# A change to a kernel

A Trainium2 kernel in raw Bass. Each change is traced through the code before it is run; then its result is given, and at the end why.

## The inputs

From the reference program:

~~~python
D_MODEL = 1024
BATCH = 1
SEQ = 1024
DEPTH = 1
N_META = 16
ATT_HEADS = 8
ATT_KV_HEADS = 2
ATT_GROUP = ATT_HEADS // ATT_KV_HEADS
HEAD_DIM = 64
WINDOW = 128
BLOCK = 128
RWKV_HEADS = 8
RWKV_HEAD_DIM = 64
RWKV_DIM = RWKV_HEADS * RWKV_HEAD_DIM
DECAY_LORA = 64
AAA_LORA = 64
GATE_LORA = 128
LN_X_EPS = 64e-5
N_BRANCH = 2
ATT_Q = ATT_HEADS * HEAD_DIM
ATT_KV = ATT_KV_HEADS * HEAD_DIM
ATT_COLS = ATT_Q + 2 * ATT_KV
RWKV_COLS = 3 * RWKV_DIM + DECAY_LORA + AAA_LORA + GATE_LORA
GATE_COLS = N_BRANCH * D_MODEL
IN_COLS = ATT_COLS + RWKV_COLS + GATE_COLS
N_GROUPS = 4
EXPERTS_PER_GROUP = 8
N_EXPERTS = N_GROUPS * EXPERTS_PER_GROUP
TOP_K = 2
D_EXPERT = 256
MOE_BLOCK = 128
NORM_EPS = 1e-6
kernel_name = "hybrid_swa_rwkv7_hiermoe_block"
_drawn_inputs = setup_inputs
def setup_inputs(seed: int = 0) -> dict:
    key = jax.random.key(seed)
    ks = jax.random.split(key, 32)
    L, D = DEPTH, D_MODEL
    nrm = lambda k, shape, s: jax.random.normal(k, shape, jnp.float32) * s
    return {
        "x": nrm(ks[0], (BATCH, SEQ, D), 1.0),
        "meta_tokens": nrm(ks[1], (N_META, D), 1.0),
        "norm_mix_g": 1.0 + nrm(ks[2], (L, D), 0.05),
        "w_in": nrm(ks[3], (L, D, IN_COLS), D ** -0.5),
        "shift_mu": jax.random.uniform(ks[4], (L, RWKV_COLS), jnp.float32),
        "w0": jax.random.uniform(ks[5], (L, RWKV_DIM), jnp.float32, minval=-6.0, maxval=-1.0),
        "w_decay_up": nrm(ks[6], (L, DECAY_LORA, RWKV_DIM), DECAY_LORA ** -0.5),
        "a0": nrm(ks[7], (L, RWKV_DIM), 0.5),
        "w_aaa_up": nrm(ks[8], (L, AAA_LORA, RWKV_DIM), 0.5 * AAA_LORA ** -0.5),
        "w_gate_up": nrm(ks[9], (L, GATE_LORA, RWKV_DIM), GATE_LORA ** -0.5),
        "k_k": 0.85 + nrm(ks[10], (L, RWKV_DIM), 0.1),
        "k_a": 1.0 + nrm(ks[11], (L, RWKV_DIM), 0.1),
        "r_k": nrm(ks[12], (L, RWKV_HEADS, RWKV_HEAD_DIM), 0.1),
        "ln_x_g": 1.0 + nrm(ks[13], (L, RWKV_DIM), 0.1),
        "ln_x_b": nrm(ks[14], (L, RWKV_DIM), 0.01),
        "attn_sinks": nrm(ks[15], (L, ATT_HEADS), 1.0),
        "w_o_attn": nrm(ks[16], (L, ATT_Q, D), ATT_Q ** -0.5),
        "w_o_rwkv": nrm(ks[17], (L, RWKV_DIM, D), RWKV_DIM ** -0.5),
        "w_out": nrm(ks[18], (L, D, D), D ** -0.5),
        "norm_ffn_g": 1.0 + nrm(ks[19], (L, D), 0.05),
        "w_grp": nrm(ks[20], (L, D, N_GROUPS), D ** -0.5),
        "b_grp": nrm(ks[21], (L, N_GROUPS), 0.01),
        "w_exp": nrm(ks[22], (L, D, N_EXPERTS), D ** -0.5),
        "b_exp": nrm(ks[23], (L, N_EXPERTS), 0.01),
        "e_gate": nrm(ks[24], (L, N_EXPERTS, D, D_EXPERT), D ** -0.5),
        "e_up": nrm(ks[25], (L, N_EXPERTS, D, D_EXPERT), D ** -0.5),
        "e_down": nrm(ks[26], (L, N_EXPERTS, D_EXPERT, D), D_EXPERT ** -0.5),
        "norm_final_g": 1.0 + nrm(ks[27], (D,), 0.05),
    }
def setup_inputs(seed=0):
    import zlib
    import numpy as np
    out = dict(_drawn_inputs(seed))
    spreads = {}
    factors = {'ln_x_b': 5.476, 'attn_sinks': 2.701, 'b_grp': 28.641, 'b_exp': 4.253}
    for name, (base, spread) in spreads.items():
        noise = np.random.default_rng([zlib.crc32(name.encode()), seed]).standard_normal(out[name].shape)
        drawn = base * np.exp(spread * noise) if base else spread * noise
        out[name] = __import__('jax').numpy.asarray(drawn.astype(out[name].dtype))
    for name, factor in factors.items():
        out[name] = (out[name] * factor).astype(out[name].dtype)
    return out
~~~

## The kernel

This version passes the check below. Parts that the changes do not touch are left out, as marked.

~~~python
from contextlib import ExitStack
import numpy as np
import concourse.bass as bass
from concourse import mybir
F32 = mybir.dt.float32
I32 = mybir.dt.int32
U32 = mybir.dt.uint32
U8 = mybir.dt.uint8
ACT = mybir.ActivationFunctionType
ALU = mybir.AluOpType
AX = mybir.AxisListType
P = 128
D = 1024
KD = D // P
SEQ = 1024
META = 16
NB = SEQ // P
# ... lines 18 to 31 left out
CH_Q, CH_K, CH_V, CH_RR, CH_RK, CH_RV, CH_WA, CH_G, CHUNKS = 0, 4, 5, 6, 10, 14, 18, 19, 20
CH_MIX = CH_RK
GATE0 = CHUNKS * P
EPS = 1e-6
LN_EPS = 64e-5
DECAY = float(np.exp(-0.5))
E = 32
# ... lines 39 to 41 left out
TOPK = 2
BLOCKS = -(-(SEQ * TOPK + E * (P - 1)) // P)
# ... lines 44 to 46 left out
def constants():
    i = np.arange(P)
    row, col = i[:, None], i[None, :]
# ... lines 50 to 77 left out
class Chain:
    def __init__(self, eng, sem, base=0):
        self.eng, self.sem, self.base, self.n = eng, sem, base, 0
    def add(self, ins):
        self.n += 1
        return ins.then_inc(self.sem, 1)
    def join(self):
        self.eng.wait_ge(self.sem, self.base + self.n)
# ... lines 86 to 88 left out
def norm_and_turn(nc, sems, t, d):
    loaded, xa, xb, squared, scaled, turned, taken, own = sems(
# ... lines 91 to 93 left out
    with ExitStack() as ctx:
        sb = lambda n, s, dt=F32: ctx.enter_context(nc.sbuf_tensor(n, s, dt))
# ... lines 96 to 98 left out
        sq = sb("sq", [P, D])
        ssq = sb("ssq", [P, NB + 1])
        rstd = sb("rstd", [P, NB + 1])
        xs = sb("xs", [P, 2, D])
        ps = ctx.enter_context(nc.psum_tensor("turn_ps", [P, 2, KD, P], F32))
        ident, xnT = t["ident"], t["xnT"]
        block = ctx.enter_context(nc.Block())
# ... lines 106 to 113 left out
        def _(sp):
            xv = d["x"].rearrange("b (n p) d -> p (b n) d", p=P)
            sp.dma_start(xmeta[:, :], d["meta_tokens"][:, :]).then_inc(xa, 16)
            sp.dma_start(xall[:, 0:PER], xv[:, 0:PER]).then_inc(xa, 16)
            sp.dma_start(gmix[:, :], d["norm_mix_g"].rearrange("l (c p) -> p (l c)", p=P), allow_slow_non_contiguous=True).then_inc(loaded, 16)
            sp.dma_start(ident[:, :], d["c_ident"]).then_inc(loaded, 16)
            sp.dma_start(xall[:, PER:], xv[:, PER:]).then_inc(xb, 16)
            for half in range(2):
                load_w_in(sp, t, d, half, half * t["w_cols"])
            sp.wait_ge(taken, 4 + 2 * (NB + 1))
            sp.dma_start(d["xn_spill"].rearrange("p (c j) -> p c j", c=KD), xnT[:, :, META:T]).then_inc(t["spilled"], 16)
        @block.scalar
        def _(act):
            act.wait_ge(own, 2)
            for g in range(GROUPS):
                act.wait_ge(xb if g else xa, 16 if g else 32)
                for rows, src, _, n, _ in tiles(act, g):
                    act.wait_ge(squared, n + 1)
                    act.activation(sq[0:rows, :], src, ACT.Square, accum_out=ssq[0:rows, bass.ds(n, 1)]).then_inc(squared, 1)
                cols = slice(0 if g == 0 else 1 + g * PER, 1 + (g + 1) * PER)
                act.wait_ge(own, 2 + 3 * g + 1)
                act.activation(rstd[:, cols], ssq[:, cols], ACT.Sqrt).then_inc(own, 1)
# ... lines 136 to 146 left out
        def _(v):
# ... lines 148 to 152 left out
            for g in range(GROUPS):
                cols = slice(0 if g == 0 else 1 + g * PER, 1 + (g + 1) * PER)
                v.wait_ge(squared, 1 + 1 + (g + 1) * PER)
                v.tensor_scalar(ssq[:, cols], ssq[:, cols], 1.0 / D, EPS, ALU.mult, ALU.add).then_inc(own, 1)
                v.wait_ge(own, 2 + 3 * g + 2)
                v.reciprocal(rstd[:, cols], rstd[:, cols]).then_inc(own, 1)
                v.wait_ge(own, 2 + 3 * g + 3)
# ... lines 160 to 170 left out
        def _(pe):
            pe.sem_inc(turned, 2)
            pe.sem_inc(taken, 4)
            pe.wait_ge(loaded, 32)
            for g in range(GROUPS):
                for rows, _, _, n, u in tiles(pe, g):
                    pe.wait_ge(scaled, n + 2)
                    pe.wait_ge(taken, 2 * n + 2)
                    for c in range(KD):
                        last = pe.transpose(ps[:, u, c, 0:rows], xs[0:rows, u, c * P:(c + 1) * P], ident[0:rows, 0:rows])
                    last.then_inc(turned, 1)
def load_w_in(sp, t, d, half, col):
    wv = d["w_in"].rearrange("l (c p) n -> p (l c) n", p=P)
    sp.dma_start(t["w_in_sb"][:, half], wv[:, :, bass.ds(col, t["w_cols"])]).then_inc(t["w_in_loaded"][half], 16)
def project(nc, sems, t, d):
    mm, ev, sh, used, own, mus = sems("p_mm", "p_ev", "p_sh", "p_used", "p_own", "p_mu")
    wl, wl2 = t["w_in_loaded"]
    CPL = t["w_cols"] // P
    STEPS = CHUNKS // (2 * CPL)
    with ExitStack() as ctx:
        sb = lambda n, s, dt=F32: ctx.enter_context(nc.sbuf_tensor(n, s, dt))
# ... lines 192 to 197 left out
        block = ctx.enter_context(nc.Block())
        @block.sync
        def _(sp):
            sp.dma_start(mu[:, CH_RR:CHUNKS], d["shift_mu"].rearrange("l (c p) -> p (l c)", p=P), allow_slow_non_contiguous=True).then_inc(mus, 16)
            with sp.Fori(1, STEPS) as i:
                for half in range(2):
                    sp.wait_ge(mm, (i - 1) * 2 * CPL + (half + 1) * CPL)
                    load_w_in(sp, t, d, half, i * (2 * CPL * P) + half * CPL * P)
            sp.wait_ge(t["spilled"], 16)
        @block.tensor
        def _(pe):
            with pe.Fori(0, STEPS) as i:
                for half in range(2):
                    pe.wait_ge(wl2 if half else wl, (i + 1) * 16)
                    for c in range(CPL):
                        n = half * CPL + c
                        pe.wait_ge(ev, i * (2 * CPL) + n + 1)
                        for g in range(NGROUPS):
                            for k in range(KD):
                                last = pe.matmul(ps[:, n % 2, g, 0:GROUP], w[:, half, k, c * P:(c + 1) * P],
                                                 xnT[:, k, g * GROUP:(g + 1) * GROUP], start=(k == 0), stop=(k == KD - 1))
                        last.then_inc(mm, 1)
        @block.scalar
        def _(act):
            act.sem_inc(ev, 2)
            with act.Fori(0, STEPS) as i:
                for n in range(2 * CPL):
                    act.wait_ge(mm, i * (2 * CPL) + n + 1)
                    act.wait_ge(sh, i * (2 * CPL) + n + 1)
                    act.activation(raw[:, n % 2, 1:1 + TG].rearrange("p (g j) -> p g j", g=NGROUPS),
                                   ps[:, n % 2, :, 0:GROUP], ACT.Copy).then_inc(ev, 1)
        @block.vector
        def _(v):
            v.memset(raw[:, :, 0:1], 0.0).then_inc(own, 1)
            v.memset(mu[:, 0:CH_RR], 0.0).then_inc(own, 1)
            v.memset(cT[:, :, 0:PAD], 0.0).then_inc(own, 1)
            v.sem_inc(sh, 2)
            v.wait_ge(own, 3)
            v.wait_ge(mus, 16)
            with v.Fori(0, STEPS) as i:
                for n in range(2 * CPL):
                    v.wait_ge(ev, i * (2 * CPL) + n + 3)
                    v.wait_ge(sh, i * (2 * CPL) + n + 2)
                    v.tensor_tensor(tmp[:, :], raw[:, n % 2, 0:T], raw[:, n % 2, 1:1 + T], ALU.subtract).then_inc(used, 1)
                    v.wait_ge(used, i * (2 * CPL) + n + 1)
                    out = cT[:, bass.ds(i * (2 * CPL) + n, 1), PAD:TP].rearrange("p a j -> p (a j)")
                    col = i * (2 * CPL) + n
                    v.scalar_tensor_tensor(out, tmp[:, :], mu[:, bass.ds(col, 1)], raw[:, n % 2, 1:1 + T],
                                           ALU.mult, ALU.add).then_inc(sh, 1)
def mix(nc, sems, t, d):
# ... lines 248 to 251 left out
    s = dict(zip([n[2:] for n in names.split()], sems(*names.split())))
    NV, NA = t["mix_counts"]
    with ExitStack() as ctx:
        sb = lambda n, sh, dt=F32: ctx.enter_context(nc.sbuf_tensor(n, sh, dt))
        ident, cT = t["ident"], t["cT"]
# ... lines 257 to 292 left out
        block = ctx.enter_context(nc.Block())
        TURNED = range(1, PASSES - 1)
# ... lines 295 to 297 left out
        def firsts(m, l, g, turned=0):
            before = 4 * PASSES_0 + (2 * PASSES + 2 * len(TURNED)) * m if not isinstance(m, int) or m >= 0 else 0
            own = (g, 2 + 4 * (l - 1) + 2 * g + turned, 2 + 4 * len(TURNED) + g)
# ... lines 301 to 305 left out
        def apart(eng):
            eng.sem_inc(t["tick"], 1)
# ... lines 308 to 312 left out
        def _(sp):
            for dst, name in ((headones[:, :], "c_headones"), (upper[:, :, :], "c_upper"), (lower[:, :], "c_lower"),
                              (lev_in, "c_lev"), (reset[:, :], "c_reset")):
                sp.dma_start(dst, d[name]).then_inc(s["par"], 16)
            sp.wait_ge(s["init"], 1)
            sp.dma_start(wup[0:64, 0], d["w_decay_up"][0]).then_inc(s["par"], 16)
            sp.dma_start(wup[64:128, 1], d["w_aaa_up"][0]).then_inc(s["par"], 16)
            sp.dma_start(gup[:, :], d["w_gate_up"][0]).then_inc(s["par"], 16)
            for dst, name in ((hw0, "w0"), (ha0, "a0"), (kkw, "k_k"), (hka, "k_a"), (lng, "ln_x_g"), (lnb, "ln_x_b")):
                sp.dma_start(dst, d[name].rearrange("l (c p) -> p (l c)", p=P), allow_slow_non_contiguous=True).then_inc(s["par"], 16)
            sp.dma_start(rkw, d["r_k"].rearrange("l (c a) k -> (a k) (l c)", a=2), allow_slow_non_contiguous=True).then_inc(s["par"], 16)
            sp.dma_start(sink[:, :], d["attn_sinks"][0:1, :].broadcast_to([P, HEADS])).then_inc(s["par"], 16)
            bv = d["c_bias"].rearrange("(b p) n -> b p n", p=P)
            sp.dma_start(bias[:, :, :], bv[1]).then_inc(s["bias"], 16)
            with sp.Fori(2, NBLK) as i:
                sp.wait_ge(s["lgt"], (i - 1) * HEADS)
                sp.dma_start(bias[:, :, :], bv[bass.ds(i, 1)]).then_inc(s["bias"], 16)
        N_PAR = 16 * 16
        @block.scalar
        def _(act):
# ... lines 333 to 340 left out
            act.sem_inc(s["att"], 1)
            def stage_low(j, first=False):
# ... lines 343 to 345 left out
                act.activation(lora[0:64, :], cT[0:64, CH_WA, bass.ds(j * P, P)], ACT.Tanh).then_inc(s["lora"], 1)
                act.activation(lora[64:128, :], cT[64:128, CH_WA, bass.ds(j * P, P)], ACT.Copy).then_inc(s["lora"], 1)
# ... lines 348 to 351 left out
            def stage_attention(j, link):
                act.wait_ge(s["qk"], (j - 1) * HEADS + 1)
                apart(act)
                act.activation(qs[:, :, :], cols(CH_Q, j, 4), ACT.Copy).then_inc(s["st"], 1)
# ... lines 356 to 378 left out
            def key_norm(j):
                act.wait_ge(s["rn"], 2 * j + 1)
                act.activation(kp[:, :, :], kp[:, :, :], ACT.Sqrt).then_inc(s["rec"], 1)
            def body(i, base, first=False, last_block=False):
# ... lines 383 to 393 left out
                for l in range(PASSES_0 if first else PASSES):
# ... lines 395 to 403 left out
                    if l == 1:
                        if not first:
                            act.wait_ge(s["mx"], m + 1)
                            act.activation(es, dsk, ACT.Exp).then_inc(s["es"], 1)
                            for h in range(HEADS):
                                act.activation(lg[:, h], lg[:, h], ACT.Exp, bias=nmx[:, h:h + 1], accum_out=ls[:, h:h + 1]).then_inc(s["pe"], 1)
# ... lines 410 to 445 left out
                for n in range(4):
                    act.wait_ge(s["tp"], 6 * m + n + 1)
                    act.activation(pT[:, n // 2, 4 * (n % 2):4 * (n % 2) + 4], wide_ps((0, 1, 2, 7)[n]), ACT.Copy).then_inc(s["tpc"], 1)
                    if n == 1:
                        act.wait_ge(s["yc"], m + 1)
                        act.activation(tmp[:, :, :], yT, ACT.Square).then_inc(s["sqr"], 1)
# ... lines 452 to 455 left out
                act.activation(th[:, :, :], th[:, :, :], ACT.Sqrt).then_inc(s["sd"], 1)
# ... lines 457 to 476 left out
        def _(v):
# ... lines 478 to 490 left out
            v.sem_inc(s["fin"], 1)
# ... lines 492 to 505 left out
            def key_norm(j):
                v.wait_ge(s["ss"], j + 1)
# ... lines 508 to 533 left out
            def body(i, base, first=False, last_block=False):
# ... lines 535 to 561 left out
                if not first:
# ... lines 563 to 567 left out
                    v.sem_inc(s["mx"], 1)
# ... lines 569 to 617 left out
                v.wait_ge(s["sd"], m + 1)
# ... lines 619 to 641 left out
        def _(pe):
            pe.wait_ge(s["par"], N_PAR)
            pe.transpose(bank[0][0:META, 0:P], cT[:, CH_V, PAD:P], ident[:, :]).then_inc(s["qk"], 1)
            pe.wait_ge(s["vm"], 1)
            def low_rank(j):
                pe.wait_ge(s["lora"], 2 * j + 2)
                for n, sem in enumerate((s["mmw"], s["mma"])):
# ... lines 649 to 651 left out
            def key_sums(j):
                pe.wait_ge(s["kkr"], j + 1)
                pe.matmul(bank[0][:, :], headones[:, :], kp[:, :, :].rearrange("p c j -> p (c j)"), start=True, stop=True).then_inc(s["ss"], 1)
            def body(i, first=False, last_block=False):
                m, prep = i - 1, not last_block
                if not first:
                    pe.wait_ge(s["st"], m + 1)
                    pe.wait_ge(s["kb"], 4 * m + 4)
                    pe.wait_ge(s["Sn"], i)
                for h in range(HEADS):
# ... lines 662 to 665 left out
                    if h == 3:
# ... lines 667 to 674 left out
                        pe.transpose(bank[1][:, 0:P], vas[:, :], ident[:, :]).then_inc(s["tt"], 1)
# ... lines 676 to 819 left out
def merge(nc, sems, t, d):
    lg0, lg1, lo0, lo1, xl0, xl1, mm, th, sm, dn = sems(*(f"g_{k}" for k in "lg0 lg1 lo0 lo1 xl0 xl1 mm th sm dn".split()))
    ldg, ldo = (lg0, lg1), (lo0, lo1)
    HALF = SEQ // 2
    CPL = 2
    UNITS = 2 * CPL * 2
    STEPS = KD // (2 * CPL)
    K2 = RD // P
    with ExitStack() as ctx:
        sb = lambda n, s, dt=F32: ctx.enter_context(nc.sbuf_tensor(n, s, dt))
# ... lines 830 to 838 left out
        block = ctx.enter_context(nc.Block())
        @block.sync
        def _(sp):
# ... lines 842 to 845 left out
            def load_gates(half, j):
                for b in range(2):
                    sp.dma_start(w[:, half, b * KD:(b + 1) * KD], gates[:, :, bass.ds(GATE0 + b * D + j * P, CPL * P)]).then_inc(ldg[half], 16)
# ... lines 849 to 851 left out
            for part, sem in enumerate((xl0, xl1)):
# ... lines 853 to 856 left out
            with sp.Fori(1, STEPS) as i:
                for half in range(2):
                    sp.wait_ge(mm, (i - 1) * UNITS + (half + 1) * UNITS // 2)
# ... lines 860 to 863 left out
        def _(pe):
            pe.sem_inc(dn, 2)
            with pe.Fori(0, STEPS) as i:
                for n in range(UNITS):
# ... lines 868 to 872 left out
                    rows = slice(part * HALF, (part + 1) * HALF)
# ... lines 874 to 886 left out
                    last.then_inc(mm, 1)
        @block.scalar
        def _(act):
            with act.Fori(0, STEPS) as i:
                for n in range(UNITS):
                    act.wait_ge(mm, i * UNITS + n + 1)
                    act.wait_ge(dn, i * UNITS + n + 1)
                    act.activation(g2[:, n % 2], bank[n % 2][:, 0:2], ACT.Tanh, scale=0.5).then_inc(th, 1)
        @block.vector
        def _(v):
            with v.Fori(0, STEPS) as i:
                for n in range(UNITS):
                    c, part = n // 2, n % 2
                    v.wait_ge(th, i * UNITS + n + 1)
                    v.wait_ge(dn, i * UNITS + n + 2)
                    for b in range(2):
                        v.scalar_tensor_tensor(m2[:, b], g2[:, n % 2, b], 1.0, bank[n % 2][:, 2 + b], ALU.add, ALU.mult).then_inc(sm, 1)
                    v.wait_ge(sm, (i * UNITS + n) * 2 + 2)
                    out = cT[:, bass.ds(CH_MIX + i * (2 * CPL) + c, 1), P + part * HALF:P + (part + 1) * HALF]
                    v.tensor_tensor(out.rearrange("p a j -> p (a j)"), m2[:, 0], m2[:, 1], ALU.add).then_inc(dn, 1)
def route(nc, sems, t, d):
    names = "r_ld r_x0 r_x1 r_ms r_mm r_h r_sq r_m r_sd r_xn r_st0 r_st1 r_tp r_xt r_lg r_e r_ex r_oh r_rk r_v"
    ld, x0, x1, msr, mm, hd, sqd, msd, sdd, xnd, st0, st1, tp, xt, lgd, eg, ex, oh, rk, own = sems(*names.split())
    NV = t["route_count"]
    tick = t["tick"]
    with ExitStack() as ctx:
        sb = lambda n, s, dt=F32: ctx.enter_context(nc.sbuf_tensor(n, s, dt))
        ident, cT = t["ident"], t["cT"]
# ... lines 915 to 918 left out
        iota, before, ones = sb("iota", [P, E]), sb("before", [P, P]), sb("ones", [P, P])
        ms = sb("ms", [P, 2, KD, P])
        xb = sb("xb", [P, 2, D])
        h1 = sb("h1", [P, 2, D])
        xn = sb("xn2", [P, 2, D])
        sq = sb("sq2", [P, D])
        x2T = sb("x2T", [P, KD, P])
        sc = sb("sc", [P, 16])
        ss, rs, m0, sg, e2, dv, exv, g1, gidx, ones1 = (sc[:, n:n + 1] for n in range(10))
# ... lines 928 to 937 left out
        h1v, xn2v = (d[n].rearrange("(n p) d -> n p d", p=P) for n in ("h1_rows", "xn2_rows"))
        block = ctx.enter_context(nc.Block())
        STEPS = NB // 2
        @block.sync
        def _(sp):
            sp.dma_start(wr[:, :, 0:NG], d["w_grp"].rearrange("l (c p) n -> p (l c) n", p=P)).then_inc(ld, 16)
            sp.dma_start(wr[:, :, NG:], d["w_exp"].rearrange("l (c p) n -> p (l c) n", p=P)).then_inc(ld, 16)
            sp.dma_start(br[:, 0:NG], d["b_grp"][0:1, :].broadcast_to([P, NG])).then_inc(ld, 16)
            sp.dma_start(br[:, NG:], d["b_exp"][0:1, :].broadcast_to([P, E])).then_inc(ld, 16)
            sp.dma_start(gf[:, :], d["norm_ffn_g"][0:1, :].broadcast_to([P, D])).then_inc(ld, 16)
            sp.dma_start(iota[:, :], d["c_iota"]).then_inc(ld, 16)
            sp.dma_start(before[:, :], d["c_upper"][:, 0]).then_inc(ld, 16)
            with sp.Fori(0, STEPS) as i:
                for u, (sx, st) in enumerate(((x0, st0), (x1, st1))):
                    sp.wait_ge(hd, 2 * i + u + 1)
                    sp.dma_start(xb[:, u], xv[bass.ds(2 * i + u, 1)]).then_inc(sx, 16)
                for u, st in enumerate((st0, st1)):
                    sp.wait_ge(hd, 2 * i + u + 3)
                    sp.dma_start(h1v[bass.ds(2 * i + u, 1)], h1[:, u]).then_inc(st, 16)
                    sp.wait_ge(xnd, 2 * i + u + 1)
                    sp.dma_start(xn2v[bass.ds(2 * i + u, 1)], xn[:, u]).then_inc(st, 16)
            sp.wait_ge(st0, 32 * STEPS + 32)
            sp.wait_ge(st1, 32 * STEPS + 32)
        @block.scalar
        def _(act):
            act.sem_inc(mm, 2)
            def stationary(n, u):
                act.wait_ge(mm, n + 1)
                act.sem_inc(tick, 1)
                act.activation(ms[:, u], cT[:, CH_MIX:CH_MIX + KD, bass.ds(P + n * P, P)], ACT.Copy).then_inc(msr, 1)
            def norm(n, u):
                act.wait_ge(hd, n + 3)
                act.activation(sq[:, :], h1[:, u], ACT.Square, accum_out=ss).then_inc(sqd, 1)
                act.wait_ge(msd, n + 1)
                act.activation(rs, ss, ACT.Sqrt).then_inc(sdd, 1)
            def step(n, u, ahead=2):
# ... lines 974 to 981 left out
                act.activation(junk[:, :], gl8[:, :], ACT.Exp, bias=m0, accum_out=sg).then_inc(ex, 1)
# ... lines 983 to 993 left out
        def _(v):
            v.memset(gl8[:, :], NEG).then_inc(own, 1)
            v.memset(ones[:, :], 1.0).then_inc(own, 1)
            v.memset(carry[:, :], 0.0).then_inc(own, 1)
            v.sem_inc(hd, 2)
            v.sem_inc(sdd, 1)
            v.sem_inc(lgd, 1)
            v.wait_ge(ld, 7 * 16)
            def norm(n, u, pair, link):
                v.wait_ge(x1 if u else x0, 16 * pair + 16)
                v.wait_ge(mm, n + 3)
# ... lines 1005 to 1009 left out
                v.sem_inc(hd, 1)
                v.wait_ge(sqd, n + 1)
                v.tensor_scalar(ss, ss, 1.0 / D, EPS, ALU.mult, ALU.add).then_inc(msd, 1)
                v.wait_ge(sdd, n + 2)
                link(v.reciprocal(rs, rs))
                v.scalar_tensor_tensor(xn[:, u], h1[:, u], rs, gf[:, :], ALU.mult, ALU.mult).then_inc(xnd, 1)
            def router(n, link):
# ... lines 1017 to 1019 left out
                v.sem_inc(tick, 1)
                link(v.max(m8[:, :], gl8[:, :]))
                v.sem_inc(tick, 1)
# ... lines 1023 to 1028 left out
                v.sem_inc(tick, 1)
                link(v.max(m8[:, :], flat))
                v.sem_inc(tick, 1)
                link.add(v.max_index(i8[:, :], m8[:, :], flat))
                link(v.tensor_tensor(dv, m8[:, 1:2], m8[:, 0:1], ALU.subtract))
                v.sem_inc(eg, 1)
# ... lines 1035 to 1044 left out
                link.add(v.tensor_scalar(t["wts"][:, bass.ds(n, 1), 0], g1, 0.5, None, ALU.mult))
                link(v.tensor_scalar(t["wts"][:, bass.ds(n, 1), 1], g1, exv, 0.5, ALU.mult, ALU.mult))
            def ranks(n, link):
# ... lines 1048 to 1051 left out
                link(v.tensor_reduce(t["ranks"][:, bass.ds(n, 1), :].rearrange("p a k -> p (a k)"), pr[:, :, :], AX.X, ALU.add))
# ... lines 1053 to 1070 left out
        def _(pool):
            pool.sem_inc(st0, 32)
            pool.sem_inc(st1, 32)
        @block.tensor
        def _(pe):
            pe.wait_ge(ld, 7 * 16)
            pe.wait_ge(t["wout_loaded"], 16)
            pe.wait_ge(own, 3)
            def product(n, u):
# ... lines 1080 to 1085 left out
                last.then_inc(mm, 1)
# ... lines 1087 to 1095 left out
            def ranks(n):
# ... lines 1097 to 1102 left out
            with pe.Fori(0, STEPS - 1) as i:
                for k in range(2):
                    n = 2 * i + k + 1
                    product(n + 1, k)
                    ranks(n - 1)
                    router(n, (k + 1) % 2)
            ranks(NB - 2)
            router(NB - 1, (NB - 1) % 2)
            ranks(NB - 1)
def table(nc, sems, t, d):
    ld, own, zs, sc, sl, yz = sems("t_ld", "t_own", "t_zs", "t_sc", "t_sl", "t_yz")
    R2 = NB * TOPK
    with ExitStack() as ctx:
        sb = lambda n, s, dt=F32: ctx.enter_context(nc.sbuf_tensor(n, s, dt))
        iota, over, blockno = sb("iota_t", [P, E]), sb("over", [P, NB]), sb("blockno", [P, BLOCKS])
        tokno = sb("tokno", [P, NB], I32)
        zero, zrow = sb("zero", [P, BLOCKS], I32), sb("zrow", [P, D])
        cmp, nblk, end, start = sb("cmp", [P, E, NB]), sb("nblk", [P, E]), sb("end", [P, E]), sb("start", [P, E])
        one = sb("one_t", [P, E])
        oh, rb, pos = sb("oh_t", [P, R2, E]), sb("rb", [P, R2]), sb("pos", [P, R2])
        rc = sb("rc", [P, R2, NB])
        sidx = sb("sidx", [P, R2], I32)
        be, bc = sb("be", [1, BLOCKS]), sb("bc", [1, BLOCKS, E])
        block = ctx.enter_context(nc.Block())
        eids, ranks = (t[n][:, :, :].rearrange("p n k -> p (n k)") for n in ("eids", "ranks"))
        @block.sync
        def _(sp):
            sp.dma_start(iota[:, :], d["c_iota"]).then_inc(ld, 16)
            sp.dma_start(over[:, :], d["c_over"]).then_inc(ld, 16)
            sp.dma_start(blockno[:, :], d["c_blockno"]).then_inc(ld, 16)
            sp.dma_start(tokno[:, :], d["c_tokno"]).then_inc(ld, 16)
            sp.wait_ge(own, 1)
            sp.dma_start(d["slot_tok"].rearrange("(p b) a -> p (b a)", p=P), zero[:, :]).then_inc(zs, 16)
            sp.wait_ge(sc, 16 * R2)
            sp.dma_start(t["slots"][:, 0:BLOCKS], d["slot_tok"].rearrange("(p b) a -> p (b a)", p=P)).then_inc(sl, 16)
            sp.wait_ge(sl, 16)
        @block.vector
        def _(v):
            link = Chain(v, own)
# ... lines 1142 to 1147 stand in the diff
            rows = lambda x, n: x.unsqueeze(1).broadcast_to([P, n, x.shape[1]])
            link(v.tensor_tensor(cmp[:, :, :], wide(t["carry"][:, :], NB), rows(over[:, :], E), ALU.is_gt))
            link(v.tensor_reduce(nblk[:, :], cmp[:, :, :], AX.X, ALU.add))
            link(v.tensor_tensor_scan(end[:, :], one[:, :], nblk[:, :], 0.0, ALU.mult, ALU.add))
            link(v.tensor_tensor(start[:, :], end[:, :], nblk[:, :], ALU.subtract))
            link(v.tensor_copy(t["used"][:, :], end[0:1, E - 1:E]))
            link(v.tensor_tensor(bc[:, :, :], end[0:1, :].unsqueeze(1).broadcast_to([1, BLOCKS, E]),
                                 blockno[0:1, :].unsqueeze(2).broadcast_to([1, BLOCKS, E]), ALU.is_le))
            link(v.tensor_reduce(be[:, :], bc[:, :, :], AX.X, ALU.add))
            link(v.tensor_scalar(t["bexp"][:, :], be[:, :], float(E - 1), None, ALU.min))
            link(v.tensor_tensor(oh[:, :, :], wide(eids, E), rows(iota[:, :], R2), ALU.is_equal))
            link(v.tensor_tensor(oh[:, :, :], oh[:, :, :], rows(start[:, :], R2), ALU.mult))
            link(v.tensor_reduce(rb[:, :], oh[:, :, :], AX.X, ALU.add))
            link(v.tensor_tensor(rc[:, :, :], wide(ranks, NB), rows(over[:, :], R2), ALU.is_ge))
            link(v.tensor_reduce(pos[:, :], rc[:, :, :], AX.X, ALU.add))
            link(v.tensor_scalar(pos[:, :], pos[:, :], 1.0, None, ALU.subtract))
            link(v.tensor_tensor(rb[:, :], rb[:, :], pos[:, :], ALU.add))
            link(v.scalar_tensor_tensor(pos[:, :], pos[:, :], -float(P), ranks, ALU.mult, ALU.add))
            link.add(v.scalar_tensor_tensor(sidx[:, :], pos[:, :], float(BLOCKS), rb[:, :], ALU.mult, ALU.add))
            link(v.scalar_tensor_tensor(t["ydest"][:, :], rb[:, :], float(P), pos[:, :], ALU.mult, ALU.add))
            t["table_own"] = link.n
        @block.scalar
        def _(act):
            act.wait_ge(yz, 1)
            with act.Fori(SURE, BLOCKS) as n:
                act.dma_start(d["y_rows"].rearrange("(n p) d -> n p d", p=P)[bass.ds(n, 1)], zrow[:, :]).then_inc(yz, 16)
            act.wait_ge(yz, 1 + 16 * (BLOCKS - SURE))
        @block.gpsimd
        def _(pool):
            pool.wait_ge(own, t["table_own"])
            pool.wait_ge(zs, 16)
            for n in range(R2):
                pool.indirect_dma_start(d["slot_tok"], bass.IndirectOffsetOnAxis(sidx[:, n:n + 1], 0),
                                        tokno[:, n // TOPK:n // TOPK + 1], None).then_inc(sc, 16)
def experts(nc, sems, t, d):
    DEPTH_W = 4
    wgu, wdn, xg, yst = ([sems(f"e_{k}{u}")[0] for u in range(DEPTH_W)] for k in ("wgu", "wdn", "xg", "yst"))
    ix, tp, xt, mm, th, hm, ht, hc, dm, ye, own = sems(*(f"e_{k}" for k in "ix tp xt mm th hm ht hc dm ye own".split()))
    FK = F // P
    tick = t["tick"]
    with ExitStack() as ctx:
        sb = lambda n, s, dt=F32: ctx.enter_context(nc.sbuf_tensor(n, s, dt))
        ident = t["ident"]
        w = sb("w_gu", [P, DEPTH_W, 2, KD, F])
        wd = sb("w_dn", [P, DEPTH_W, FK, D])
        idx = [sb(f"idx{u}", [P, 1], I32) for u in range(DEPTH_W)]
# ... lines 1194 to 1199 left out
        ps_h = ctx.enter_context(nc.psum_tensor("hh_ps", [P, 2, 2, F], F32))
        ps_t = ctx.enter_context(nc.psum_tensor("ht_ps", [P, 512], F32))
        ps_y = ctx.enter_context(nc.psum_tensor("y_ps", [P, D], F32))
        eg, eu = (d[n].rearrange("l e (p c) f -> (l e) p (c f)", p=P) for n in ("e_gate", "e_up"))
        ed = d["e_down"].rearrange("l e (p c) n -> (l e) p (c n)", p=P)
        yv = d["y_rows"].rearrange("(n p) d -> n p d", p=P)
        block = ctx.enter_context(nc.Block())
        def turns(n):
            return n // DEPTH_W + 1
        def both(eng, run):
            used = eng.value_load(t["used"][0:1, 0:1], min_val=0, max_val=BLOCKS)
            run(0, SURE)
            with eng.If(used > SURE):
                run(SURE, BLOCKS)
            apart(eng)
        def apart(eng):
            eng.sem_inc(tick, 1)
        @block.sync
        def _(sp):
            def load(e, u):
                sp.dma_start(w[:, u, 0].rearrange("p c f -> p (c f)"), eg[bass.ds(e, 1)]).then_inc(wgu[u], 16)
                sp.dma_start(w[:, u, 1].rearrange("p c f -> p (c f)"), eu[bass.ds(e, 1)]).then_inc(wgu[u], 16)
                sp.dma_start(wd[:, u].rearrange("p c n -> p (c n)"), ed[bass.ds(e, 1)]).then_inc(wdn[u], 16)
            def store(n, u):
                sp.wait_ge(ye, 2 * n + 3)
                sp.dma_start(yv[bass.ds(n, 1)], y[:, u % 2]).then_inc(yst[u % 2], 16)
            sp.sem_inc(yst[0], 16)
            sp.sem_inc(yst[1], 16)
            def run(lo, hi):
                for n in range(lo, lo + DEPTH_W):
                    e = sp.value_load(t["bexp"][0:1, n:n + 1], min_val=0, max_val=E - 1)
                    if lo:
                        sp.wait_ge(dm, n - 1)
                    load(e, n % DEPTH_W)
                with sp.Fori(lo // DEPTH_W + 1, hi // DEPTH_W) as i:
                    for u in range(DEPTH_W):
                        n = i * DEPTH_W + u
                        e = sp.value_load(t["bexp"][0:1, bass.ds(n, 1)], min_val=0, max_val=E - 1)
                        sp.wait_ge(dm, n - 1)
                        load(e, u)
                        store(n - DEPTH_W, u)
                for n in range(hi - DEPTH_W, hi):
# ... lines 1242 to 1248 stand in the diff
                pool.tensor_copy(idx[u][:, :], t["slots"][:, u:u + 1]).then_inc(ix, 1)
            def run(lo, hi):
                with pool.Fori(lo // DEPTH_W, hi // DEPTH_W) as i:
                    for u in range(DEPTH_W):
                        n = i * DEPTH_W + u
                        pool.wait_ge(ix, n + 1)
                        pool.wait_ge(tp, n + 1)
                        pool.sem_inc(tick, 1)
                        pool.indirect_dma_start(xr[u][:, :], None, d["xn2_rows"], bass.IndirectOffsetOnAxis(idx[u][:, :], 0)).then_inc(xg[u], 16)
                        pool.wait_ge(xg[u], 16 * i + 16)
                        nxt = t["slots"][:, bass.ds(n + DEPTH_W, 1)]
                        pool.tensor_copy(idx[u][:, :], nxt).then_inc(ix, 1)
            both(pool, run)
        @block.tensor
        def _(pe):
            pe.sem_inc(tp, DEPTH_W)
            pe.sem_inc(dm, 2)
            pe.sem_inc(xt, 2)
            def turn(n, u, i):
                pe.wait_ge(xg[u], i)
                pe.wait_ge(xt, 2 * n + 2)
                for k in range(KD):
                    last = pe.transpose(ps_x[:, k], xr[u][:, k:D:KD], ident[:, :])
                last.then_inc(tp, 1)
            def up(n, u, i):
# ... lines 1274 to 1278 left out
                last.then_inc(mm, 1)
            def turn_hidden(n, u):
                pe.wait_ge(hm, n + 3)
                pe.wait_ge(hc, n + 1)
                for k in range(FK):
                    last = pe.transpose(ps_t[:, k * P:(k + 1) * P], hmid[:, u % 2, k:F:FK], ident[:, :])
# ... lines 1285 to 1315 left out
        def _(act):
            def take_x(n, u):
                act.wait_ge(tp, n + DEPTH_W + 1)
                act.wait_ge(mm, n + 1)
# ... lines 1320 to 1322 left out
            act.sem_inc(mm, 2)
            act.sem_inc(hc, 1)
            def body(n, u, i, more=True):
                act.wait_ge(mm, n + 3)
# ... lines 1327 to 1333 left out
            def run(lo, hi):
                take_x(lo, 0)
                with act.Fori(lo // DEPTH_W, hi // DEPTH_W - 1) as i:
# ... lines 1337 to 1342 left out
        def _(v):
            v.sem_inc(hm, 2)
            v.sem_inc(ye, 1)
            def hidden(n, u):
                v.wait_ge(th, n + 1)
                v.scalar_tensor_tensor(sg[:, u % 2], sg[:, u % 2], 1.0, ps_h[:, u % 2, 0], ALU.add, ALU.mult).then_inc(own, 1)
                v.wait_ge(own, n + 1)
                v.tensor_tensor(hmid[:, u % 2], sg[:, u % 2], ps_h[:, u % 2, 1], ALU.mult).then_inc(hm, 1)
            def take_y(n, u, rounds):
                v.wait_ge(dm, n + 3)
                v.wait_ge(yst[u % 2], 16 * rounds)
                for hf in range(2):
                    c = slice(hf * 512, hf * 512 + 512)
                    v.tensor_copy(y[:, u % 2, c], ps_y[:, c]).then_inc(ye, 1)
            def run(lo, hi):
                hidden(lo, 0)
                last_turn = hi // DEPTH_W - 1
                with v.Fori(lo // DEPTH_W, last_turn) as i:
                    for u in range(1, DEPTH_W + 1):
                        n = i * DEPTH_W + u
                        hidden(n, u % DEPTH_W)
                        take_y(n - 1, (u - 1) % DEPTH_W, i * 2 + (u - 1) // 2 + 1)
                for n in range(last_turn * DEPTH_W + 1, hi):
                    hidden(n, n % DEPTH_W)
                    take_y(n - 1, (n - 1) % DEPTH_W, (n - 1) // 2 + 1)
# ... lines 1368 to 1445 stand in the diff
        def sems(*names):
# ... lines 1447 to 1458 stand in the diff
            t["w_cols"] = 2 * P
            with nc.sbuf_tensor("xnT", [P, KD, TG], F32) as xnT, nc.sbuf_tensor("w_in_sb", [P, 2, KD, t["w_cols"]], F32) as w_in_sb:
                t["xnT"], t["w_in_sb"] = xnT, w_in_sb
                norm_and_turn(nc, sems, t, d)
                project(nc, sems, t, d)
            mix(nc, sems, t, d)
            t["wout_loaded"], = sems("wout_loaded")
            with nc.sbuf_tensor("wout", [P, KD, D], F32) as wout:
                t["wout"] = wout
# ... lines 1468 to 1473 stand in the diff
        "k_k", "k_a", "r_k", "ln_x_g", "ln_x_b", "attn_sinks", "w_o_attn", "w_o_rwkv", "w_out", "norm_ffn_g",
        "w_grp", "b_grp", "w_exp", "b_exp", "e_gate", "e_up", "e_down", "norm_final_g"]
def kernel(**inputs):
    import numpy as _np
    import concourse.bacc as _bacc
    from concourse import mybir as _mybir
    from concourse.bass_utils import run_bass_kernel_spmd as _run
    nc = _bacc.Bacc("TRN2", target_bir_lowering=False, num_devices=1)
    arrays, d = {}, {}
    named = [(n, inputs[n]) for n in _INS] + [("c_" + n, a) for n, a in constants().items()]
    for name, a in named:
        a = _np.ascontiguousarray(a)
        arrays["in_" + name] = a
        d[name] = nc.dram_tensor("in_" + name, a.shape, _mybir.dt.from_np(a.dtype), kind="ExternalInput").ap()
    d["out"] = nc.dram_tensor("out", (1, SEQ, D), F32, kind="ExternalOutput").ap()
# ... lines 1489 to 1493 left out
SCRATCH = [("xn_spill", (P, KD * SEQ), F32), ("xn2_rows", (SEQ, D), F32), ("h1_rows", (SEQ, D), F32),
           ("slot_tok", (BLOCKS * P, 1), I32), ("y_rows", (BLOCKS * P, D), F32)]
~~~

## The check

Each version is built for the chip and then run in the instruction-level simulator with its race detector on. The run must end, and the outputs must be finite and agree with the reference within bounds. A version can fail by a data race, a semaphore race, a deadlock, NaN or inf, wrong values, a read of memory that it has not written, or a refusal by the build. The simulator fills memory that was never written with NaN and refuses most reads of bytes that still belong to an earlier tile.

## Change 1, to the kernel above

~~~diff
--- before.py
+++ after.py
@@ -1142,6 +1142,7 @@
             link.add(v.memset(zero[:, :], 0))
             v.memset(zrow[:, :], 0.0).then_inc(yz, 1)
             link.add(v.memset(t["slots"][:, BLOCKS:], 0))
+            link.add(v.memset(t["wts"][:, NB:], 0.0))
             link(v.memset(one[:, :], 1.0))
             v.wait_ge(ld, 64)
             wide = lambda x, n: x.unsqueeze(2).broadcast_to([P, x.shape[1], n])
@@ -1242,7 +1243,9 @@
                     store(n, n % DEPTH_W)
                 for k in range(2):
                     sp.wait_ge(yst[k], 16 * (hi // 2 + 1))
+            sp.dma_start(t["h1_sb"][:, :, :], d["h1_rows"].rearrange("(n p) d -> p n d", p=P)).then_inc(t["h1_loaded"], 16)
             both(sp, run)
+            sp.wait_ge(t["h1_loaded"], 16)
         @block.gpsimd
         def _(pool):
             for u in range(DEPTH_W):
@@ -1368,78 +1371,95 @@
                 take_y(hi - 1, (hi - 1) % DEPTH_W, (hi - 1) // 2 + 1)
             both(v, run)
 def combine(nc, sems, t, d):
-    ld, h0, h1s, ga, gb, s0, s1, sqd, sdd, own, msd, ixs = sems(
-        *(f"c_{k}" for k in "ld h0 h1 ga gb s0 s1 sq sd own ms ix".split()))
-    tick = t["tick"]
+    DEPTH = 4
+    names = "ld s0 s1 sq sd own ms dg mm".split()
+    ld, s0, s1, sqd, sdd, own, msd, dg, mm = sems(*(f"c_{k}" for k in names))
+    rows = sems(*(f"c_rows{u}" for u in range(DEPTH)))
     NV = t["combine_count"]
     with ExitStack() as ctx:
         sb = lambda n, s, dt=F32: ctx.enter_context(nc.sbuf_tensor(n, s, dt))
+        ident, h = t["ident"], t["h1_sb"]
         g = sb("g_final", [P, D])
-        h = sb("h_c", [P, 2, D])
-        ya = [[sb(f"y{k}{u}", [P, D]) for k in range(TOPK)] for u in range(2)]
-        idx = [[sb(f"yi{k}{u}", [P, 1], I32) for k in range(TOPK)] for u in range(2)]
+        ya = [[sb(f"y{n}_{k}", [P, D]) for k in range(TOPK)] for n in range(NB)]
+        diag = sb("diag", [P, 2, TOPK, P])
         o = sb("o_c", [P, 2, D])
         sq = sb("sq_c", [P, D])
-        sc = sb("sc_c", [P, 2])
-        ss, rs = sc[:, 0:1], sc[:, 1:2]
-        h1v = d["h1_rows"].rearrange("(n p) d -> n p d", p=P)
+        sc = sb("sc_c", [P, 2, 2])
+        ps_y, ps_s = (ctx.enter_context(nc.psum_tensor(n, [P, 2, D], F32)) for n in ("yy_ps", "sum_ps"))
         ov = d["out"].rearrange("b (n p) d -> (b n) p d", p=P)
         block = ctx.enter_context(nc.Block())
-        STEPS = NB // 2
-        xs = (ga, gb)
         @block.sync
         def _(sp):
             sp.dma_start(g[:, :], d["norm_final_g"].rearrange("(a n) -> a n", a=1).broadcast_to([P, D])).then_inc(ld, 16)
-            with sp.Fori(0, STEPS) as i:
-                for u, sh in enumerate((h0, h1s)):
+            with sp.Fori(0, NB // 2) as i:
+                for u, st in enumerate((s0, s1)):
                     sp.wait_ge(msd, 2 * i + u + 1)
-                    sp.dma_start(h[:, u], h1v[bass.ds(2 * i + u, 1)]).then_inc(sh, 16)
-                for u, st in enumerate((s0, s1)):
-                    sp.wait_ge(msd, 2 * i + u + 3)
                     sp.dma_start(ov[bass.ds(2 * i + u, 1)], o[:, u]).then_inc(st, 16)
-            sp.wait_ge(s0, 16 * STEPS + 16)
-            sp.wait_ge(s1, 16 * STEPS + 16)
+            sp.wait_ge(s0, 16 * (NB // 2) + 16)
+            sp.wait_ge(s1, 16 * (NB // 2) + 16)
         @block.gpsimd
         def _(pool):
             pool.sem_inc(s0, 16)
             pool.sem_inc(s1, 16)
-            with pool.Fori(0, STEPS) as i:
-                for u in range(2):
-                    pool.wait_ge(msd, 2 * i + u + 1)
+            for n in range(NB):
+                if n >= DEPTH:
+                    pool.wait_ge(rows[n % DEPTH], 32 * (n // DEPTH))
+                for k in range(TOPK):
+                    pool.indirect_dma_start(ya[n][k][:, :], None, d["y_rows"],
+                                            bass.IndirectOffsetOnAxis(t["ydest"][:, n * TOPK + k:n * TOPK + k + 1], 0)).then_inc(rows[n % DEPTH], 16)
+        @block.tensor
+        def _(pe):
+            for n in range(NB):
+                pe.wait_ge(dg, 2 * n + 2)
+                pe.wait_ge(rows[n % DEPTH], 32 * (n // DEPTH) + 32)
+                if n >= 2:
+                    pe.wait_ge(sqd, 2 * (n - 2) + 1)
+                for hf in range(2):
+                    c = slice(hf * 512, hf * 512 + 512)
                     for k in range(TOPK):
-                        col = (2 * i + u) * TOPK + k
-                        pool.tensor_copy(idx[u][k][:, :], t["ydest"][:, bass.ds(col, 1)]).then_inc(ixs, 1)
-                    pool.wait_ge(ixs, (2 * i + u) * TOPK + TOPK)
-                    pool.sem_inc(tick, 1)
-                    for k in range(TOPK):
-                        pool.indirect_dma_start(ya[u][k][:, :], None, d["y_rows"], bass.IndirectOffsetOnAxis(idx[u][k][:, :], 0)).then_inc(xs[u], 16)
+                        last = pe.matmul(ps_y[:, n % 2, c], diag[:, n % 2, k], ya[n][k][:, c], start=(k == 0), stop=(k == TOPK - 1))
+                last.then_inc(mm, 1)
         @block.scalar
         def _(act):
-            with act.Fori(0, STEPS) as i:
+            with act.Fori(0, NB // 2) as i:
                 for u in range(2):
                     n = 2 * i + u
                     act.wait_ge(sqd, 2 * n + 1)
-                    act.activation(sq[:, :], h[:, u], ACT.Square, accum_out=ss).then_inc(sdd, 1)
+                    act.activation(sq[:, :], ps_s[:, u], ACT.Square, accum_out=sc[:, u, 0:1]).then_inc(sdd, 1)
                     act.wait_ge(sqd, 2 * n + 2)
-                    act.activation(rs, ss, ACT.Sqrt).then_inc(sdd, 1)
+                    act.activation(sc[:, u, 1:2], sc[:, u, 0:1], ACT.Sqrt).then_inc(sdd, 1)
         @block.vector
         def _(v):
-            v.sem_inc(msd, 2)
+            def diagonals(n, u):
+                for k in range(TOPK):
+                    v.tensor_scalar(diag[:, u, k], ident[:, :], t["wts"][:, bass.ds(n, 1), k], None, ALU.mult).then_inc(dg, 1)
+            v.sem_inc(mm, 1)
             v.wait_ge(ld, 16)
-            with v.Fori(0, STEPS) as i:
+            v.wait_ge(t["h1_loaded"], 16)
+            diagonals(0, 0)
+            with v.Fori(0, NB // 2) as i:
                 link = Chain(v, own, i * NV)
                 for u in range(2):
                     n = 2 * i + u
-                    v.wait_ge(h1s if u else h0, 16 * i + 16)
-                    v.wait_ge(xs[u], 32 * i + 32)
-                    link(v.scalar_tensor_tensor(h[:, u], ya[u][0][:, :], t["wts"][:, bass.ds(n, 1), 0], h[:, u], ALU.mult, ALU.add))
-                    v.scalar_tensor_tensor(h[:, u], ya[u][1][:, :], t["wts"][:, bass.ds(n, 1), 1], h[:, u], ALU.mult, ALU.add).then_inc(sqd, 1)
+                    v.wait_ge(mm, n + 1)
+                    diagonals(n + 1, (u + 1) % 2)
+                    v.wait_ge(mm, n + 2)
+                    hn = h[:, bass.ds(n, 1)].rearrange("p a d -> p (a d)")
+                    for hf in range(2):
+                        c = slice(hf * 512, hf * 512 + 512)
+                        link.add(v.tensor_tensor(ps_s[:, u, c], ps_y[:, u, c], hn[:, c], ALU.add))
+                    link.join()
+                    v.sem_inc(sqd, 1)
                     v.wait_ge(sdd, 2 * n + 1)
-                    v.tensor_scalar(ss, ss, 1.0 / D, EPS, ALU.mult, ALU.add).then_inc(sqd, 1)
+                    v.tensor_scalar(sc[:, u, 0:1], sc[:, u, 0:1], 1.0 / D, EPS, ALU.mult, ALU.add).then_inc(sqd, 1)
                     v.wait_ge(sdd, 2 * n + 2)
-                    link(v.reciprocal(rs, rs))
+                    link(v.reciprocal(sc[:, u, 1:2], sc[:, u, 1:2]))
                     v.wait_ge(s1 if u else s0, 16 * i + 16)
-                    v.scalar_tensor_tensor(o[:, u], h[:, u], rs, g[:, :], ALU.mult, ALU.mult).then_inc(msd, 1)
+                    for hf in range(2):
+                        c = slice(hf * 512, hf * 512 + 512)
+                        link.add(v.scalar_tensor_tensor(o[:, u, c], ps_s[:, u, c], sc[:, u, 1:2], g[:, c], ALU.mult, ALU.mult))
+                    link.join()
+                    v.sem_inc(msd, 1)
             assert link.n == NV, link.n
 def program(nc, d):
     with ExitStack() as ctx:
@@ -1447,12 +1467,12 @@
             return [ctx.enter_context(nc.semaphore(n)) for n in names]
         sb = lambda n, s, dt=F32: ctx.enter_context(nc.sbuf_tensor(n, s, dt))
         t = {"ident": sb("ident", [P, P]), "carry": sb("carry", [P, E]), "eids": sb("eids", [P, NB, TOPK]),
-             "ranks": sb("ranks", [P, NB, TOPK]), "wts": sb("wts", [P, NB, TOPK]), "bexp": sb("bexp", [1, BLOCKS], I32), "used": sb("used", [1, 1], I32),
+             "ranks": sb("ranks", [P, NB, TOPK]), "wts": sb("wts", [P, NB + 1, TOPK]), "bexp": sb("bexp", [1, BLOCKS], I32), "used": sb("used", [1, 1], I32),
              "slots": sb("slots", [P, BLOCKS + 4], I32), "ydest": sb("ydest", [P, NB * TOPK], I32)}
         t["tick"], = sems("tick")
         t["mix_counts"] = (41, 3)
         t["route_count"] = 52
-        t["combine_count"] = 4
+        t["combine_count"] = 10
         with nc.sbuf_tensor("cT", [P, CHUNKS, TP], F32) as cT:
             t["cT"] = cT
             t["spilled"], *t["w_in_loaded"] = sems("spilled", "w_in_0", "w_in_1")
@@ -1468,6 +1488,8 @@
                 merge(nc, sems, t, d)
                 route(nc, sems, t, d)
         table(nc, sems, t, d)
+        t["h1_loaded"], = sems("h1_loaded")
+        t["h1_sb"] = sb("h1_sb", [P, NB, D])
         experts(nc, sems, t, d)
         combine(nc, sems, t, d)
 _INS = ["x", "meta_tokens", "norm_mix_g", "w_in", "shift_mu", "w0", "w_decay_up", "a0", "w_aaa_up", "w_gate_up",
~~~

### Trace

**Step 1. The diff, hunk by hunk.**
- `table`: one more `link.add` memset, on `wts[:, NB:]`, semaphore `own`.
- `experts`, sync: a DMA of `h1_rows` into `h1_sb`, semaphore `h1_loaded`, waited after `both`.
- `combine`: new PSUM tensors `ps_y` and `ps_s`, sixteen `ya` buffers, `diag`, `sc` of [P,2,2]; semaphores `dg`, `mm`, `rows[0..3]`. The loads of `h`, the index copies and `tick` go. A tensor-engine part is added, and vector, scalar, pool and sync are rewritten.
- `program`: `wts` has NB+1 rows, `combine_count` is 10, `h1_sb` is [P,8,1024].

**Step 2. Table memset.** `wts[:, NB:]` is [P,1,2], inside the new shape. `own` gains one count; pool waits on `t["table_own"] = link.n`, taken from the same chain, and sync waits only for `own >= 1`, the first memset, on a FIFO engine. The next `link(...)` waits on the chain's count. The constants hold.

**Step 3. Space.** Experts per partition: `w` 4·2·8·256·4 = 65,536; `wd` 32,768; `xr` 16,384; `y` 8,192; the rest is partly left out, and the visible uses suggest 12 to 16 KB. With `h1_sb` 32,768 this is near 170 KB against about 208 KB. Combine: `ya` 65,536, `h1_sb` 32,768, `o` 8,192, `g` and `sq` 8,192, `diag` 2,048: about 117 KB. PSUM: `ps_y` 8 KB and `ps_s` 8 KB, exactly eight banks, with the experts' tensors released on exit.

**Step 4. `h1_sb` load.** Who writes `h1_rows` before the read? Route stores it, and sync waits `st0 >= 32*STEPS+32` and the same on `st1`, so every store has landed. Could the destination still be in use by table? `zrow` stores are waited by `act.wait_ge(yz, 1 + 16*(BLOCKS-SURE))`, `zero` by `zs`, the scatters by `sc`. `h1_sb` is allocated outside `experts`, so it lives through `combine`. Both sync and vector wait for 16, the full count.

**Step 5. Pool gathers.** n=0..3 issue two gathers each on `rows[n]`. n=4 waits `rows[0] >= 32`, the full sum of the pair, and n=7 waits `rows[3] >= 32`. No partial count of a later pair can fill an earlier one. Each `ya[n][k]` is its own buffer, so there is no reuse. The offset is a static column of `ydest`, as `sidx[:, n:n + 1]` is in table. The removed `tick` stood between register-valued waits and a gather; here the waits are constants, the form in which table also scatters directly after a wait. `y_rows` is complete: the `yst` waits cover the blocks that ran, and table zeroes the others.

**Step 6. `diag` by hand.** `mm` starts at 1 from vector, before `diagonals(0,0)`; the tensor engine's first increment needs `dg >= 2`, so the two increments are ordered.
- n=0: `mm >= 1` passes, `diagonals(1,1)`, dg=4. Then `mm >= 2`: product 0 is done.
- n=1: `mm >= 2`, `diagonals(2,0)` overwrites slot 0, last read by product 0. Then `mm >= 3`.
- n=4: `mm >= 5` means product 3 is done, and slot 1 is rewritten for 5.
- n=7: `mm >= 8` means product 6 is done; `diagonals(8,0)` reads `wts[:, 8]`, which is the zeroed row, within bounds. Then `mm >= 9` equals 1+8.

The tensor engine's waits are 2n+2, so 16 at the last against 18 in all. Is a cycle possible? Product n needs dg=2n+2, issued in vector trip n−1 or the prologue, and sqd=2(n−2)+1 from trip n−2. Both lie before vector's wait for product n.

**Step 7. `ps_y` banks.** Product n writes slot n%2, two 512-column fp32 halves, one bank each, with `start` and `stop` over k. Product 2 waits `sqd >= 1`, raised by `v.sem_inc(sqd, 1)` after `link.join()` on both adds of trip 0. Is that a bare sequencer increment before completion? `link.join` waits on increments attached to the adds, which closes it. Product 7 waits 11 = 2·5+1. Meanwhile vector reads the other slot's banks. One increment on the last matmul covers all four, since the Trainium skill's tensor engine page says matmuls complete in program order.

**Step 8. `ps_s` and statistics.** Scalar reads `ps_s[:, u]` after sqd 2n+1. Vector touches that slot again only after sdd 2n+1 and 2n+2, so no two engines share a bank. `sqd` gets a sequencer increment and then an engine one per trip; the next trip's first follows sdd 2n+2, which scalar gives only after sqd 2n+2. `sc[:, u]` is reused at n+2, after the joined output operations. `sq` rewrites are separated by the same chain. The 1024-column scalar read spans two banks; the skill's advanced page allows one instruction to read several PSUM banks on trn2.

**Step 9. Operand rules.** The adds take one PSUM input and one SBUF input and write fp32 to PSUM. The output operation takes `ps_s` from PSUM, with `sc` and `g` from SBUF. The skill's PSUM page forbids two PSUM tensor inputs; none has them. `hn` is [P,1024] and is sliced statically after a register offset; nothing printed shows a refusal of this form. Pool touches no PSUM.

**Step 10. Counts.** Per u: two adds, one reciprocal, two outputs = 5; twice is 10 = `NV`, base i·10. Store: `msd` rises once per n after a join, sync waits n+1. `o[:, u]` waits 16i+16, first met by pool's 16; the first store's increment depends on that wait. End: 16+4·16 = 80 = 16·4+16.

**Step 11. Values.** `diag.T @ ya` scales row p by `wts[p, n, k]`, summed over k, plus h1: the old sum. Off-diagonal zeros multiply finite rows only, since `ydest` names stored rows. Both operands are fp32.

**Step 12. Names.** The names `diag`, `yy_ps` and `sum_ps` collide with nothing printed; names in `mix` are left out. Semaphores grow by two; the printed lists suggest a total below the 256 on the core, of which some are reserved.

**Step 13. Weighing.** No fault was found. The riskiest new access is the matmul's reuse of `ps_y` and `diag` across two engines, closed by `pe.wait_ge(sqd, 2 * (n - 2) + 1)` and `v.wait_ge(mm, n + 1)`. What remains is the builder's view of names and of the sliced dynamic operand. The version is expected to pass.

Verdict before the run: it passes the check (chance of passing: 88 in 100).

### Result

The version passed the check.

## Why change 1 passed

A near version read memory that it had not written, or went out of bounds:

~~~text
RuntimeError: Attempt to read data for sbuf tensor wts (id: 10) accessed memory that's uninitialized
~~~

From that version to this one:

~~~diff
--- before.py
+++ after.py
@@ -1143,4 +1143,5 @@
             v.memset(zrow[:, :], 0.0).then_inc(yz, 1)
             link.add(v.memset(t["slots"][:, BLOCKS:], 0))
+            link.add(v.memset(t["wts"][:, NB:], 0.0))
             link(v.memset(one[:, :], 1.0))
             v.wait_ge(ld, 64)
~~~

The easiest place to break was the look-ahead in `combine`. In each trip vector calls `diagonals(n + 1, (u + 1) % 2)`, so at n=7 it reads `t["wts"][:, bass.ds(8, 1), k]`. `route` fills one row for each of the eight token tiles, rows 0 to 7. Row 8 exists only because the shape is `[P, NB + 1, TOPK]`, and its only printed writer is `link.add(v.memset(t["wts"][:, NB:], 0.0))` in `table`. The chain's next `link(...)` and its later joins cover that memset before `combine` begins.

The near version differs by exactly that line, and its run stopped on a read of `wts` that was uninitialized. The message gives no instruction; the reader is likely this n=7 `tensor_scalar`. The deciding rule, that a read of never-written bytes can fail a version, comes from the check and the message.

The extra row never reaches the output. The diagonals for n=8 go to `diag` slot 0, `mm >= 8` shows product 6 has finished with that slot, and tensor runs only products 0 to 7. So the line protects the read, not a value. On a chip the stale row would likely be harmless too (not run).

The printed waits order the reuse: `pe.wait_ge(sqd, 2 * (n - 2) + 1)` for `ps_y` and `v.wait_ge(mm, n + 1)` for `diag`.

The trace in hindsight. The forecast was right. Step 6 decided it: it ran n=7, named `wts[:, 8]` and called it the zeroed row; step 2 had checked that the memset lies inside the new shape. Recounted, the numbers hold: 18 `dg` increments against a last wait of 16, and `mm` ending at 1+8. Step 3 rested in part on left-out lines (the shapes of `xr` and `y`, and "12 to 16 KB" for the rest), and step 12 on unseen names in `mix`. The pass settles, for the build and simulator, the space, the names and the sliced dynamic operand of step 9. The closing step ranked the `ps_y` and `diag` reuse as riskiest, while the near version broke at the row 8 read.

To carry over. When a loop prepares operands one trip ahead, run its last trip by hand: check that the extra index lies inside the buffer and that some instruction writes it first, even if the result is never used.
